# A change to a kernel

A Trainium2 kernel in Tile for eight cores. Each change is traced through the code before it is run; then its result is given, and at the end why.

## The inputs

From the reference program:

~~~python
D_MODEL = 1024
BATCH = 1
SEQ = 1024
DEPTH = 1
HEAD_DIM = 64
A_HEADS = 4
A_VDIM = 2 * HEAD_DIM
B_HEADS = 8
B_KV_HEADS = 2
B_WINDOW = 128
C_HEADS = 8
C_KV_HEADS = 2
CMP_BLOCK = 32
CMP_STRIDE = 16
CMP_HIDDEN = 256
SEL_BLOCK = 64
N_SELECT = 16
C_WINDOW = 512
MIX_WIDTH = B_HEADS * HEAD_DIM
N_BRANCH = 3
D_FF = 4 * D_MODEL
NUM_BUCKETS = 32
MAX_DISTANCE = 128
TOTAL_HEADS = A_HEADS + B_HEADS + C_HEADS
Q_BLOCK = 128
SEL_Q_BLOCK = 64
NEG_INF = -1e30
FORCE_BONUS = 1e4
EPS = 1e-6
SPLIT_SIZES = (
    A_HEADS * 2 * HEAD_DIM,
    A_HEADS * 2 * HEAD_DIM,
    A_HEADS * A_VDIM,
    B_HEADS * HEAD_DIM,
    B_KV_HEADS * HEAD_DIM,
    B_KV_HEADS * HEAD_DIM,
    C_HEADS * HEAD_DIM,
    6 * C_KV_HEADS * HEAD_DIM,
    C_HEADS * 3,
    N_BRANCH * D_MODEL,
)
IN_COLS = sum(SPLIT_SIZES)
kernel_name = 'hybrid_gated_diffattn_swa_nsa'
_drawn_inputs = setup_float32
def setup_float32(seed: int = 0) -> dict:
    key = jax.random.key(0)
    ks = jax.random.split(key, 17)
    def nrm(k, shape, scale):
        return jax.random.normal(k, shape, jnp.float32) * scale
    return {
        'x': nrm(ks[0], (BATCH, SEQ, D_MODEL), 1.0),
        'w_in': nrm(ks[1], (DEPTH, D_MODEL, IN_COLS), D_MODEL ** -0.5),
        'qk_gain': 1.0 + nrm(ks[2], (DEPTH, 8, HEAD_DIM), 0.1),
        'diff_lambda': nrm(ks[3], (DEPTH, 4, HEAD_DIM), 0.1),
        'diff_subln': 1.0 + nrm(ks[4], (DEPTH, A_VDIM), 0.1),
        'sinks': nrm(ks[5], (DEPTH, B_HEADS), 0.5),
        'cmp_pos': nrm(ks[6], (DEPTH, 2, CMP_BLOCK, HEAD_DIM), 0.5),
        'cmp_w1': nrm(ks[7], (DEPTH, 2, CMP_BLOCK * HEAD_DIM, CMP_HIDDEN), (CMP_BLOCK * HEAD_DIM) ** -0.5),
        'cmp_w2': nrm(ks[8], (DEPTH, 2, CMP_HIDDEN, HEAD_DIM), CMP_HIDDEN ** -0.5),
        'w_branch': nrm(ks[9], (DEPTH, N_BRANCH, MIX_WIDTH, D_MODEL), MIX_WIDTH ** -0.5),
        'w_out': nrm(ks[10], (DEPTH, D_MODEL, D_MODEL), D_MODEL ** -0.5),
        'norm_mix': 1.0 + nrm(ks[11], (DEPTH, D_MODEL), 0.1),
        'norm_mlp': 1.0 + nrm(ks[12], (DEPTH, D_MODEL), 0.1),
        'w_up': nrm(ks[13], (DEPTH, D_MODEL, D_FF), D_MODEL ** -0.5),
        'w_down': nrm(ks[14], (DEPTH, D_FF, D_MODEL), D_FF ** -0.5),
        'rel_bias': nrm(ks[15], (NUM_BUCKETS, TOTAL_HEADS), 0.5),
    }
def setup_float32(seed=0):
    import zlib
    import numpy as np
    out = dict(_drawn_inputs(seed))
    spreads = {}
    factors = {'diff_lambda': 8.0, 'sinks': 8.0}
    for name, (base, spread) in spreads.items():
        noise = np.random.default_rng([zlib.crc32(name.encode()), seed]).standard_normal(out[name].shape)
        drawn = base * np.exp(spread * noise) if base else spread * noise
        out[name] = __import__('jax').numpy.asarray(drawn.astype(out[name].dtype))
    for name, factor in factors.items():
        out[name] = (out[name] * factor).astype(out[name].dtype)
    return out
def setup_inputs():
    return {k: jnp.asarray(v).astype(jnp.bfloat16) for k, v in setup_float32(0).items()}
~~~

## The kernel

This version passes the check below. Parts that the changes do not touch are left out, as marked.

~~~python
import contextlib
import math
import ml_dtypes
import numpy as np
import concourse.bass as bass
import concourse.tile as tile
from concourse import mybir
BF = mybir.dt.bfloat16
F32 = mybir.dt.float32
ALU = mybir.AluOpType
ACT = mybir.ActivationFunctionType
AX = mybir.AxisListType
GROUPS = [list(range(8))]
NEG = -1e30
EPS = 1e-6
LAM_INIT = 0.8 - 0.6 * math.exp(0.0)
SAFE = 60.0
VS, VW, F1 = 384, 449, 514
VA, VB = 0, 129
DEPTH = 3
def input_shard_spec():
    return {"x": (None, ("core_a", "core_b", "hbm"), None)}
def _bucket(n):
    n = np.maximum(n, 0)
    nf = np.maximum(n, 1).astype(np.float32)
    large = 16 + (np.log(nf / np.float32(16)) / np.float32(math.log(8.0)) * 16).astype(np.int32)
    return np.where(n < 16, n, np.minimum(large, 31))
# ... lines 28 to 42 left out
def _onehot():
# ... lines 44 to 46 left out
    for j in range(383):
        for s in range(2):
            if not (dist[j] >= 0 and (s == 0 or dist[j] < 128)):
                out[32, s, j] = 1.0
                continue
# ... lines 52 to 55 left out
def _bc(ap, shape):
    return ap.broadcast_to(list(shape))
def kernel(tc, ins, outs):
# ... lines 59 to 65 left out
    gdram = nc.dram_tensor("gband", [40, 384], BF)
    es = contextlib.ExitStack()
    with es:
# ... lines 69 to 77 left out
        def S():
            return ps_s.tile([128, 1024], F32, name="s", tag="s")
        def T():
            return ps_s.tile([128, 1024], BF, name="t", tag="s")
        def O():
            return ps_o.tile([128, 512], F32, name="o")
        def G():
            return ps_g.tile([128, 512], F32, name="g")
        def TG():
            return ps_g.tile([128, 1024], BF, name="tg", tag="g")
        slots = [wp.tile([128, 4096], BF, name=f"w{i}") for i in range(12)]
        def W(slot):
            return slots[slot] if slot < 12 else hall[:].rearrange("p r k t -> p (r k t)")[:, 4096:8192]
        def view(t, a, b):
            return t[:, 0:a * b].rearrange("p (a b) -> p a b", b=b)
# ... lines 93 to 95 left out
        def gld(out, in_, free=False):
            d = nc.sync.dma_start(out=out, in_=in_)
            if not free:
                if recent and (len(recent) >= depth[0] or recent[0] in hold):
                    tc.add_manual_dep(d.ins, recent[max(0, len(recent) - depth[0])].ins.name, mybir.DependencyInfo(mybir.DependencyClass.Sync, mybir.DependencyReason.DATA), reason="short queue")
                recent.append(d)
            return d
        def wload(src, slot, free=False):
            _, a, b = src.shape
            v = view(W(slot), a, b)
            for h in range(2):
                sl = slice(h * a // 2, (h + 1) * a // 2)
                gld(v[:, sl], src[:, sl], free)
            return v
        def cols(c0, n):
            return w_in[:, :, c0:c0 + n]
        xt = big.tile([128, 1024], BF, name="xt")
        zone1 = big.tile([128, 1552], BF, name="zone1")
        zone2 = big.tile([128, 1024], BF, name="zone2")
        ptc = big.tile([64, 1024], BF, name="ptc")
        hT = big.tile([128, 8, 128], BF, name="hT")
        zx = big.tile([128, 1024], F32, name="zx")
        gld(xt[:], x, True)
        gains = cp.tile([128, 8, 64], BF, name="gains")
        gld(gains[:], ins["qk_gain"][0:1].broadcast_to([128, 8, 64]), True)
        prm = cp.tile([1, 648], BF, name="prm")
        gld(prm[:, 0:640], ins["rel_bias"][:, :].rearrange("a b -> (a b)").unsqueeze(0), True)
        gld(prm[:, 640:648], ins["sinks"][0:1, :], True)
        gmix = cp.tile([128, 1024], BF, name="gmix")
        gld(gmix[:], ins["norm_mix"][0:1, :].broadcast_to([128, 1024]), True)
        cst = cp.tile([128, 2048], BF, name="cst")
# ... lines 127 to 129 left out
        rb = cp.tile([33, 20], BF, name="rb")
# ... lines 131 to 135 left out
        sink = cp.tile([128, 1], BF, name="sink")
        gld(sink[:], ins["sinks"][0:1, bass.ds(pid, 1)].broadcast_to([128, 1]), True)
        subT = cp.tile([128, 1], BF, name="subT")
        cpos = cp.tile([32, 2, 64], BF, name="cpos")
        cw2 = cp.tile([128, 2, 2, 64], BF, name="cw2")
        dlam = cp.tile([128, 4, 64], BF, name="dlam")
# ... lines 142 to 145 left out
        band = cp.tile([20, 2, 384], BF, name="band")
# ... lines 147 to 150 left out
        hank = [cp.tile([128, 256], BF, name=nm) for nm in ("hA", "hB", "hC")]
# ... lines 152 to 155 left out
        def load_c():
            for o, c0, n in ((256, (pid // 2) * 128 + 1024, 128), (384, (pid // 4) * 64 + 2176, 64), (448, pid * 3 + 3584, 3)):
                gld(wab[:, :, o:o + n], w_in[:, :, bass.ds(c0, n)])
            gld(gdram[:, :].rearrange("(h s) u -> h s u", s=2), band[:], True)
            wload(cols(2304, 512), 0)
            for t, row in zip(hank, ((pid // 2) * 2, (pid + 4) * 2 + 1, (pid + 12) * 2)):
                g0 = gdram[bass.ds(row, 1), 0:256]
                gld(t[:], bass.AP(g0.tensor, g0.offset, [[1, 128], [1, 256]]), True)
            wload(cols(2816, 512), 1)
            wload(cols(3328, 256), 2)
        def load_mid():
            gld(dlam[:], ins["diff_lambda"][0:1].broadcast_to([128, 4, 64]), True)
            gld(subT[:], ins["diff_subln"][0:1].rearrange("a p -> p a"), True)
            gld(cpos[:], ins["cmp_pos"][0].rearrange("a b c -> b a c"), True)
            gld(cw2[:], ins["cmp_w2"][0].rearrange("a (k p) d -> p a k d", p=128), True)
            for n in range(3):
                gld(wmg[:, :, n * 128:(n + 1) * 128], w_in[:, :, bass.ds(pid * 128 + (3608 + n * 1024), 128)])
            gld(cst[:, 384:2048], cdram[:, 384:2048], True)
            gld(gmix[:], ins["norm_mlp"][0:1].broadcast_to([128, 1024]), True)
            for hv in range(2):
                for a in range(2):
                    gld(cw1[hv][a * 64:(a + 1) * 64], ins["cmp_w1"][0, a, hv * 1024:(hv + 1) * 1024].rearrange("(j d) h -> d j h", d=64))
        epst = cp.tile([128, 1], F32, name="epst")
        nc.vector.memset(epst[:], EPS)
        onet = cp.tile([128, 1], F32, name="onet")
        nc.vector.memset(onet[:], 1.0)
        mhalf = cp.tile([128, 8], F32, name="mhalf")
        nc.vector.memset(mhalf[:], -0.5)
        def rstd_of(ss, n, d, m=128):
            ln = sm.tile([128, n], F32, name="ln")
            nc.scalar.activation(ln[0:m], ss, ACT.Ln, scale=1.0 / d, bias=epst[0:m])
            rs = sm.tile([128, n], F32, name="rs")
            nc.scalar.activation(rs[0:m], ln[0:m], ACT.Exp, scale=-0.5)
            return rs
        def rms_T(src, g):
            junk = wk.tile([128, 1024], BF, name="junk", tag="h")
            ss = sm.tile([128, 1], F32, name="ss")
            nc.scalar.activation(junk[:], src, ACT.Square, accum_out=ss[:])
            rs = rstd_of(ss[:], 1, 1024)
            h = wk.tile([128, 1024], BF, name="h", tag="h")
# ... lines 196 to 202 left out
        gcomb = cp.tile([128, 5, 64], F32, name="gcomb")
        for i, (a, b) in enumerate(((0, 1), (2, 3), (4, 5), (4, 6), (4, 7))):
            nc.vector.scalar_tensor_tensor(out=gcomb[:, i, :], in0=gains[:, a, :], scalar=0.125, in1=gains[:, b, :], op0=ALU.mult, op1=ALU.mult)
        bnd = sm.tile([1, 4], F32, name="bnd")
# ... lines 207 to 212 left out
        flag = cp.tile([1, 1], mybir.dt.int32, name="flag")
        nc.vector.tensor_scalar(out=flag[:], in0=bnd[:, 0:1], scalar1=SAFE, scalar2=None, op0=ALU.is_le)
        rms_T(xt[:], gmix[:])
        hall = big.tile([128, 8, 8, 128], BF, name="hall")
# ... lines 217 to 219 left out
        def proj(w, n):
            p = G()
            for k in range(8):
                nc.tensor.matmul(p[:, 0:n], hT[:, k, :], w[:, k, 0:n], start=(k == 0), stop=(k == 7))
            return p
        src1 = big.tile([128, 8, F1], BF, name="src1")
        stk = zone2[:, 0:512].rearrange("p (a g d) -> p a g d", a=2, g=2)
        def head_rstd(p, nh):
            sq = wk.tile([128, 512], F32, name="sq", tag="sq", bufs=3)
            nc.scalar.activation(sq[:, 0:nh * 64], p, ACT.Square)
            ss = sm.tile([128, 8], F32, name="ssq")
            nc.vector.tensor_reduce(ss[:, 0:nh], sq[:, 0:nh * 64].rearrange("p (h d) -> p h d", d=64), AX.X, ALU.add)
            return rstd_of(ss[:, 0:nh], nh, 64)
        def qnorm(p, nh, dst):
            rs = head_rstd(p, nh)
            nc.vector.tensor_tensor(dst, p.rearrange("p (h d) -> p h d", d=64), _bc(rs[:].unsqueeze(2), [128, nh, 64]), ALU.mult)
        def knorm(p, dst, gi):
            t = wk.tile([128, 2, 64], F32, name="kn", tag="kn")
            qnorm(p, 2, t[:])
            nc.vector.tensor_tensor(dst, t[:], _bc(gcomb[:, gi, :].unsqueeze(1), [128, 2, 64]), ALU.mult)
        def dup(dst, src, g):
            nc.scalar.copy(dst, _bc(src.unsqueeze(1), [128, 4, 64]))
        dst1 = big.tile([128, 8, F1], BF, name="dst1")
        def sparse():
            stg = wk.tile([128, 8, 128], BF, name="stg", tag="h")
# ... lines 245 to 275 left out
        ebt = [cp.tile([128, 256], BF, name="eb" + nm) for nm in "ABC"]
        eA, eB, eC = ebt
        nlam = cp.tile([128, 1], F32, name="nlam")
        esk = cp.tile([128, 5], F32, name="esk")
        cgate = cp.tile([128, 8, 3], F32, name="cgate")
        one1 = cp.tile([1, 1], F32, name="one1")
        gk = cp.tile([128, 1], F32, name="gk")
        subT8 = cp.tile([128, 1], F32, name="subT8")
        qkab = big.tile([128, 2048], BF, name="qkab")
# ... lines 285 to 289 left out
        vc = cp.tile([64, 65], BF, name="vc")
        nc.vector.memset(vc[:], 1.0)
        kcT = cp.tile([64, 64], BF, name="kcT")
        posT = cp.tile([128, 32], BF, name="posT")
        src2 = big.tile([128, 8, 448], BF, name="src2")
        src2c = big.tile([128, 8, 192], BF, name="src2c")
        dst2 = src1[:].rearrange("p s f -> p (s f)")[:, 0:3584].rearrange("p (r f) -> p r f", r=8)
        dst2c = big.tile([128, 8, 192], BF, name="dst2c")
        def bands():
            nc.vector.memset(one1[:], 1.0)
            pg = O()
            nc.tensor.matmul(pg[:, 0:1], gcomb[0:1, 0:2, :].rearrange("p a b -> p (a b)"), one1[:], start=True, stop=True)
            nc.vector.tensor_copy(gk[:], pg[:, 0:1])
            nc.gpsimd.tensor_scalar_mul(xt[:], xt[:], 2.0)
        def ebands():
            for eb, hk in zip(ebt, hank):
                pb = O()
                nc.tensor.matmul(pb[:, 0:256], anti, hk[:], start=True, stop=True)
                nc.scalar.activation(eb[:], pb[:, 0:256], ACT.Exp)
            nc.vector.memset(esk[:], 0.0)
            nc.vector.memset(esk[:, 2:3], 1e-35)
            nc.scalar.activation(esk[:, 1:2], sink[:], ACT.Exp)
        def lam():
            lt = wk.tile([128, 2, 64], F32, name="lt", bufs=1)
            lv = dlam[:].rearrange("p (a b) d -> p a b d", b=2)
            nc.vector.tensor_tensor(lt[:], lv[:, :, 0, :], lv[:, :, 1, :], ALU.mult)
            ls = sm.tile([128, 2], F32, name="ls")
            nc.vector.tensor_reduce(ls[:], lt[:], AX.X, ALU.add)
            nc.scalar.activation(ls[:], ls[:], ACT.Exp)
            nc.vector.tensor_tensor(nlam[:], ls[:, 1:2], ls[:, 0:1], ALU.subtract)
            nc.vector.tensor_scalar_add(nlam[:], nlam[:], -LAM_INIT)
            nc.vector.tensor_scalar_mul(subT8[:], subT[:], 1.0 - LAM_INIT)
        def warm(n):
            p = G()
            for _ in range(n):
                nc.tensor.matmul(p[:, 0:384], ident, cst[:, 0:384], start=True, stop=True)
        def project_qk(fill):
            p = [S(), S()]
            def main(tt, hf):
                for k in range(8):
                    nc.tensor.matmul(p[tt][:, hf * 512:(hf + 1) * 512], wab[:, k, tt * 128:(tt + 1) * 128], hall[:, hf * 4:(hf + 1) * 4, k, :], start=(k == 0), stop=(k == 7))
            def norm(tt, hf):
                c = slice(hf * 512, (hf + 1) * 512)
                dst = (qab, kab)[tt]
                sq = wk.tile([128, 512], BF, name="sqt", tag="th")
                nc.scalar.activation(sq[:], p[tt][:, c], ACT.Square)
                ms = O()
                nc.tensor.matmul(ms[:], ones64, sq[:], start=True, stop=True)
                rt = wk.tile([128, 512], F32, name="rt", tag="sq", bufs=3)
                nc.scalar.activation(rt[:], ms[:], ACT.Ln, bias=epst[:])
                nc.scalar.activation(rt[:], rt[:], ACT.Exp, scale=-0.5)
                if tt == 0:
                    nc.vector.tensor_tensor(dst[:, c], p[tt][:, c], rt[:], ALU.mult)
                else:
                    nc.vector.scalar_tensor_tensor(out=dst[:, c], in0=p[tt][:, c], scalar=gk[:], in1=rt[:], op0=ALU.mult, op1=ALU.mult)
            main(0, 0)
            main(1, 0)
            norm(0, 0)
            main(0, 1)
            norm(1, 0)
            main(1, 1)
            norm(0, 1)
            fill()
            norm(1, 1)
        def project_v(r):
            p = G()
            for j in range(2):
                for k in range(8):
                    nc.tensor.matmul(p[:, j * 196:j * 196 + 195], hall[:, r + j, k, :], wab[:, k, 256:451], start=(k == 0), stop=(k == 7))
            pv = p[:, 0:392].rearrange("p (j c) -> p j c", c=196)
            nc.vector.tensor_copy(vab[:, r:r + 2, VA:VA + 128], pv[:, :, 0:128])
            nc.scalar.copy(vab[:, r:r + 2, VB:VB + 64], pv[:, :, 128:192])
            nc.vector.tensor_copy(cgate[:, r:r + 2, :], pv[:, :, 192:195])
        def sparse_gates():
            nc.scalar.activation(cgate[:], cgate[:], ACT.Tanh, scale=0.5)
            nc.vector.tensor_scalar(out=cgate[:], in0=cgate[:], scalar1=0.5, scalar2=0.5, op0=ALU.mult, op1=ALU.add)
        def gates(n, hf):
            p = G()
            for k in range(8):
                nc.tensor.matmul(p[:], wmg[:, k, n * 128:(n + 1) * 128], hall[:, hf * 4:(hf + 1) * 4, k, :], start=(k == 0), stop=(k == 7))
            sl = slice(hf * 4, (hf + 1) * 4)
            dst = src2c[:, sl, 64:192] if n == 2 else src2[:, sl, 192 + n * 128:320 + n * 128]
            nc.scalar.activation(dst, p[:].rearrange("p (r t) -> p r t", t=128), ACT.Tanh, scale=0.5)
        pins = {}
        def pin(op):
            old = pins.pop(op.ins.engine, None)
            if old is not None:
                old.close()
            s = contextlib.ExitStack()
            s.enter_context(tc.issue_after(op.ins))
            pins[op.ins.engine] = s
        def unpin():
            for s in pins.values():
                s.close()
            pins.clear()
        def compress_in():
            pposT = TG()
            nc.tensor.transpose(pposT[:, 0:32], cpos[:].rearrange("p a d -> p (a d)"), ident[0:32, 0:32])
            nc.vector.tensor_copy(posT[:], pposT[:, 0:32])
            xc = src1[:].rearrange("p s f -> p (s f)")[:, 0:2048].rearrange("p (j n) -> p j n", n=64)
            flat = src1[:].rearrange("p s f -> p (s f)")
            tok = dst1[:, :, 256:384].rearrange("p r (n j) -> p r n j", j=16)
            for hf in range(2):
                o_ = flat[:, hf * 1023:hf * 1023 + 1024].rearrange("p (j r n) -> p r n j", r=8, n=8)
                pos = posT[:, hf * 16:(hf + 1) * 16].unsqueeze(1).unsqueeze(1)
                last = nc.vector.tensor_tensor(o_, tok, _bc(pos, [128, 8, 8, 16]), ALU.add)
            pin(last)
            return xc
        def compress(xc):
            u = wk.tile([128, 4, 64], F32, name="gu", tag="sq", bufs=3)
            sp = S()
            pos_ = [sp[:, 0:512], sp[:, 512:1024]]
            for hf in range(2):
                for jj in range(32):
                    for a in range(2):
                        last = nc.tensor.matmul(pos_[a][:, hf * 64:hf * 64 + 63], cw1[jj // 16][a * 64:(a + 1) * 64, jj % 16, hf * 128:(hf + 1) * 128],
                                                xc[a * 64:(a + 1) * 64, jj, 0:63], start=(jj == 0), stop=(jj == 31))
            pin(last)
            raw = sp[:].rearrange("p (a h n) -> p a h n", a=2, n=64)[:, :, 0:2, 0:63]
            u2 = wk.tile([128, 4, 64], F32, name="gu2", tag="sq", bufs=3)
            u3 = wk.tile([128, 4, 64], F32, name="gu3", tag="sq", bufs=3)
            gel = wk.tile([128, 4, 64], BF, name="gel", bufs=1)
            uv = u[:].rearrange("p (a h) n -> p a h n", a=2)[:, :, :, 0:63]
            u2v = u2[:].rearrange("p (a h) n -> p a h n", a=2)[:, :, :, 0:63]
            u3v = u3[:].rearrange("p (a h) n -> p a h n", a=2)[:, :, :, 0:63]
            gv = gel[:].rearrange("p (a h) n -> p a h n", a=2)[:, :, :, 0:63]
            nc.vector.tensor_copy(uv, raw)
            nc.scalar.activation(u2v, raw, ACT.Square)
            nc.vector.scalar_tensor_tensor(out=u3v, in0=u2v, scalar=1.0 / 0.044715, in1=uv, op0=ALU.add, op1=ALU.mult)
            nc.scalar.activation(u3v, u3v, ACT.Tanh, scale=0.044715 * math.sqrt(2.0 / math.pi))
            nc.vector.scalar_tensor_tensor(out=gv, in0=u3v, scalar=1.0, in1=uv, op0=ALU.add, op1=ALU.mult)
            return gel
        def compress_out(gel):
            pk = G()
            for a in range(2):
                for hf in range(2):
                    nc.tensor.matmul(pk[0:63, a * 64:(a + 1) * 64], gel[:, 2 * a + hf, 0:63], cw2[:, a, hf, :], start=(hf == 0), stop=(hf == 1))
            kcv = wk.tile([64, 128], F32, name="kcv", bufs=1)
            nc.vector.tensor_scalar_mul(kcv[0:63, :], pk[0:63, 0:128], 0.5)
            nc.vector.tensor_copy(vc[0:63, 0:64], kcv[0:63, 64:128])
            ksq = wk.tile([64, 64], F32, name="ksq", bufs=1)
            kss = sm.tile([64, 1], F32, name="kss")
            nc.scalar.activation(ksq[0:63, :], pk[0:63, 0:64], ACT.Square, scale=0.5, accum_out=kss[0:63, :])
            nc.vector.tensor_scalar(out=kss[0:63, :], in0=kss[0:63, :], scalar1=1.0 / 64, scalar2=EPS, op0=ALU.mult, op1=ALU.add)
            krs = sm.tile([64, 1], F32, name="krs")
            nc.gpsimd.tensor_tensor(krs[0:63, :], kss[0:63, :], mhalf[0:63, 0:1], ALU.pow)
            kcn = wk.tile([64, 64], BF, name="kcn", bufs=1)
            nc.vector.scalar_tensor_tensor(out=kcn[0:63, :], in0=kcv[0:63, 0:64], scalar=krs[0:63, :], in1=gcomb[0:63, 2, :], op0=ALU.mult, op1=ALU.mult)
            return kcn
        def compress_key(kcn):
            pt = TG()
            nc.tensor.transpose(pt[0:64, 0:63], kcn[0:63, :], ident[0:63, 0:63])
            nc.vector.tensor_copy(kcT[:, 0:63], pt[0:64, 0:63])
        def qT(kind, a, b):
            if kind in "AB":
                r = 0 if kind == "A" else 64
                return qab[r:r + 64, a * 128:b * 128]
            r = 0 if kind == "S" else 64
            return dst1[r:r + 64, a:b, 0:128]
        def kT(kind, a, b):
            if kind in "AB":
                r = 0 if kind == "A" else 64
                return kab[r:r + 64, a * 128:b * 128]
            r = 0 if kind == "S" else 64
            return dst1[r:r + 64, a:b, 128:256]
        def vV(kind, kb, v0, dv):
            return (vab if kind in "AB" else dst1)[:, kb, v0:v0 + dv]
        def load_wb():
            return [wload(ins["w_branch"][0, n].rearrange("(k p) c -> p k c", p=128), (11, 0, 1)[n]) for n in range(3)]
        def load_wo(i):
            return wload(ins["w_out"][0].rearrange("(k p) c -> p k c", p=128)[:, :, i * 512:(i + 1) * 512], 2 + i)
        SU = (7, 8, 9, 10, 4, 5, 6, 12)
        SD = (11, 0, 1, 2, 7, 8, 9, 3)
        def load_wu(i):
            return wload(ins["w_up"][0].rearrange("(k p) c -> p k c", p=128)[:, :, i * 512:(i + 1) * 512], SU[i])
        def load_wd(i):
            hf, k = divmod(i, 4)
            return wload(ins["w_down"][0][k * 1024:(k + 1) * 1024, hf * 512:(hf + 1) * 512].rearrange("(k p) c -> p k c", p=128), SD[i])
        def exchange(dst, src):
            with tc.collective(replica_groups=GROUPS, shared_outs=[dst], sems=1) as cc:
                inc = cc.remote_dma_broadcast_einops(dst, src, remote_sem=cc.sems[0], rearrange="R p S f -> S p R f")
                cc.wait_inc(cc.sems[0], inc, acquire=[dst])
        def send_ab():
            exchange(dst2, src2[:])
        mix = view(zone1, 12, 128)
        mixT = view(qkab, 12, 128)
        def turn_mix(q, e):
            pt = TG()
            for j in range(4):
                c = slice(j * 128, (j + 1) * 128)
                if q == 0:
                    nc.tensor.transpose(pt[:, c], mix[:, j, :], ident)
                    continue
                for h in range(2):
                    src = dst2[:, 2 * j + h, 128:192] if q == 1 else dst2c[:, 2 * j + h, 0:64]
                    nc.tensor.transpose(pt[h * 64:(h + 1) * 64, c], src, ident)
            return e(mixT[:, q * 4:(q + 1) * 4].rearrange("p a b -> p (a b)"), pt[:, 0:512])
        def turn_a():
            turn_mix(0, lambda o_, i_: nc.scalar.activation(o_, i_, ACT.Copy, scale=subT8[:]))
        st = {}
        def mix_1():
            oa = wk.tile([128, 4, 128], F32, name="oa", tag="sq", bufs=3)
            d2 = dst2.rearrange("p (h c) f -> p h c f", c=2)
            op = nc.vector.scalar_tensor_tensor(out=oa[:], in0=d2[:, :, 1, 0:128], scalar=nlam[:], in1=d2[:, :, 0, 0:128], op0=ALU.mult, op1=ALU.add)
            pin(op)
            st["oa"] = oa
        def mix_2():
            oa = st["oa"]
            oss = sm.tile([128, 4], F32, name="oss")
            for h in range(4):
                junk = wk.tile([128, 128], BF, name="junk4", tag="th")
                op = nc.scalar.activation(junk[:], oa[:, h, :], ACT.Square, accum_out=oss[:, h:h + 1])
            pin(op)
            nc.vector.tensor_scalar(out=oss[:], in0=oss[:], scalar1=1.0 / 128, scalar2=EPS, op0=ALU.mult, op1=ALU.add)
            ors = sm.tile([128, 4], F32, name="ors")
            nc.gpsimd.tensor_tensor(ors[:], oss[:], mhalf[:, 0:4], ALU.pow)
            st["ors"] = ors
        def mix_3():
            oa, ors = st["oa"], st["ors"]
            for h in range(4):
                op = nc.scalar.activation(mix[:, h, :], oa[:, h, :], ACT.Copy, scale=ors[:, h:h + 1])
            pin(op)
        def attend_plain():
            spans = {"A": (0, eA, 8), "B": (64, eB, 2), "S": (0, eC, 8), "W": (64, eC, 5)}
            def blocks(kind, order):
                return [(kind, i, kb) for i in order for kb in range(i, max(-1, i - spans[kind][2]), -1)]
            def tiles(x, y):
                x, y, made = list(x), list(y), []
                while x or y:
                    lo = [(b, c * 128) for c, b in enumerate(x[:4])]
                    x = x[4:]
                    src = y or x
                    hi = [(b, 512 + c * 128) for c, b in enumerate(src[:4])]
                    del src[:4]
                    made.append((lo, hi))
                return made
            where = {}
            def step(lohi):
                lo, hi = lohi
                sp = S()
                pt = rp.tile([128, 1024], BF, name="pt")
                at = {}
                for x in range(4):
                    for part in lohi:
                        if x < len(part):
                            (kind, i, kb), c = part[x]
                            nc.tensor.matmul(sp[:, c:c + 128], kT(kind, kb, kb + 1), qT(kind, i, i + 1), start=True, stop=True, skip_group_check=True)
                            where[kind, i, kb] = (pt, c)
                            at[c] = (kind, i, kb)
                nlo, nhi = len(lo) * 128, len(hi) * 128
                if nlo == 512 or not nhi:
                    spans_ = [(0, nlo + nhi)]
                else:
                    spans_ = [(0, nlo), (512, 512 + nhi)]
                for a, b in spans_:
                    if b > a:
                        nc.scalar.activation(pt[:, a:b], sp[:, a:b], ACT.Exp)
                done = set()
                for c in sorted(at):
                    kind, i, kb = at[c]
                    if c in done:
                        continue
                    eb = spans[kind][1]
                    if kb == i:
                        n = 2 if at.get(c + 128) == (kind, i, i - 1) else 1
                        nc.vector.tensor_tensor(pt[:, c:c + n * 128], pt[:, c:c + n * 128], eb[:, 0:n * 128], ALU.mult)
                        if n == 2:
                            done.add(c + 128)
                    elif kb == i - 1:
                        nc.vector.tensor_tensor(pt[:, c:c + 128], pt[:, c:c + 128], eb[:, 128:256], ALU.mult)
                    elif kind == "W" and kb == i - 4:
                        nc.vector.tensor_tensor(pt[:, c:c + 128], pt[:, c:c + 128], cst[:, 512:640], ALU.mult)
            def weighted(po, kind, i, c0, v, v0, dv):
                lo = max(0, i + 1 - spans[kind][2])
                for kb in range(i, lo - 1, -1):
                    pt, c = where[kind, i, kb]
                    nc.tensor.matmul(po[:, c0:c0 + dv], pt[:, c:c + 128], v[:, kb, v0:v0 + dv], start=(kb == i), stop=(kb == lo), skip_group_check=True)
            def finish_ab(i0):
                po = O()
                for j in range(2):
                    weighted(po, "A", i0 + j, j * 194, vab, VA, 129)
                    weighted(po, "B", i0 + j, j * 194 + 129, vab, VB, 65)
                pv = po[:, 0:388].rearrange("p (j c) -> p j c", c=194)
                rs = sm.tile([128, 2, 2], F32, name="rs2")
                nc.vector.tensor_tensor(rs[:], pv[:, :, 128:194:65], _bc(esk[:, 0:2].unsqueeze(1), [128, 2, 2]), ALU.add)
                nc.vector.reciprocal(rs[:], rs[:])
                nc.vector.tensor_tensor(src2[:, i0:i0 + 2, 0:128], pv[:, :, 0:128], _bc(rs[:, :, 0:1], [128, 2, 128]), ALU.mult)
                nc.vector.tensor_tensor(src2[:, i0:i0 + 2, 128:192], pv[:, :, 129:193], _bc(rs[:, :, 1:2], [128, 2, 64]), ALU.mult)
            def finish_c(i0):
                po = O()
                for j in range(2):
                    i, b = i0 + j, j * 195
                    weighted(po, "S", i, b + 65, dst1, VS, 65)
                    weighted(po, "W", i, b + 130, dst1, VW, 65)
                    mm = nc.tensor.matmul(po[:, b:b + 65], ptc[0:63, i * 128:(i + 1) * 128], vc[0:63, :], start=True, stop=True, skip_group_check=True)
                if i0 == 0:
                    pin(mm)
                pv = po[:, 0:390].rearrange("p (j b c) -> p j b c", j=2, b=3)
                rs = sm.tile([128, 2, 3], F32, name="rs3")
                nc.vector.tensor_tensor(rs[:], pv[:, :, :, 64], _bc(esk[:, 2:5].unsqueeze(1), [128, 2, 3]), ALU.add)
                nc.vector.reciprocal(rs[:], rs[:])
                nc.vector.tensor_tensor(rs[:], rs[:], cgate[:, i0:i0 + 2, :], ALU.mult)
                t = wk.tile([128, 2, 3, 64], F32, name="ct", tag="sq", bufs=3)
                nc.vector.tensor_tensor(t[:], pv[:, :, :, 0:64], _bc(rs[:].unsqueeze(3), [128, 2, 3, 64]), ALU.mult)
                nc.vector.tensor_tensor(t[:, :, 0], t[:, :, 0], t[:, :, 1], ALU.add)
                return nc.vector.tensor_tensor(src2c[:, i0:i0 + 2, 0:64], t[:, :, 0], t[:, :, 2], ALU.add)
            def compressed():
                sp = S()
                for h in range(2):
                    nc.tensor.matmul(sp[0:63, h * 512:(h + 1) * 512], kcT[:, 0:63], dst1[0:64, h * 4:(h + 1) * 4, 0:128], start=True, stop=True, skip_group_check=True)
                nc.scalar.activation(ptc[0:63, :], sp[0:63, :], ACT.Exp)
                nc.vector.tensor_tensor(ptc[0:63, :], ptc[0:63, :], cst[0:63, 1024:2048], ALU.mult)
            warm(8)
            project_qk(lambda: (project_v(0), project_v(2)))
            ab = tiles(blocks("A", range(8)), blocks("B", range(8)))
            cc_ = tiles(blocks("S", range(7, -1, -1)), blocks("W", range(7, -1, -1)))
            sparse()
            ebands()
            project_v(4)
            project_v(6)
            depth[0] = 2
            load_wb()
            load_wo(0)
            depth[0] = 3
            load_wo(1)
            for i in range(4):
                load_wu(i)
            lam()
            step(ab[0])
            step(ab[1])
            step(ab[2])
            finish_ab(0)
            gates(0, 0)
            step(ab[3])
            finish_ab(2)
            gates(0, 1)
            step(ab[4])
            xc = compress_in()
            gates(1, 0)
            gel = compress(xc)
            load_wu(4)
            step(ab[5])
            finish_ab(4)
            step(ab[6])
            kcn = compress_out(gel)
            gates(1, 1)
            step(cc_[0])
            finish_ab(6)
            send_ab()
            compress_key(kcn)
            sparse_gates()
            step(cc_[1])
            compressed()
            step(cc_[2])
            gates(2, 0)
            step(cc_[3])
            finish_c(6)
            step(cc_[4])
            mix_1()
            step(cc_[5])
            mix_2()
            gates(2, 1)
            step(cc_[6])
            finish_c(4)
            step(cc_[7])
            mix_3()
            step(cc_[8])
            turn_mix(1, nc.vector.tensor_copy)
            turn_a()
            pin(finish_c(2))
            recent[:] = [finish_c(0)]
            hold[:] = recent
            pin(recent[0])
            load_wu(5)
            load_wu(6)
            load_wu(7)
            unpin()
        def attend_max():
            turn = [0]
            ring = W(10)
            project_qk(lambda: None)
            sparse()
            ebands()
            load_wb()
            load_wo(0)
            for i in range(3):
                load_wu(i)
            lam()
            for r in range(0, 8, 2):
                project_v(r)
            sparse_gates()
            load_wo(1)
            compress_key(compress_out(compress(compress_in())))
            load_wu(4)
            load_wu(5)
            for n in range(3):
                for hf in range(2):
                    gates(n, hf)
            load_wu(6)
            load_wu(7)
            def scores(i, kind, lo, hk, far_mask):
                nk = (i + 1 - lo) * 128
                sp = S()
                q = qT(kind, i, i + 1)
                mm = []
                for b0 in range(lo, i + 1, 4):
                    b1 = min(b0 + 4, i + 1)
                    c0 = (b0 - lo) * 128
                    mm.append((sp[:, c0:c0 + (b1 - b0) * 128], q, kT(kind, b0, b1), c0 // 512))
                for kb in (i - 1, i):
                    if kb < lo:
                        continue
                    c0 = (kb - lo) * 128
                    hcol = 128 if kb == i - 1 else 0
                    mm.append((sp[:, c0:c0 + 128], hk[:, hcol:hcol + 128], anti, c0 // 512))
                if far_mask:
                    mm.append((sp[:, 0:128], ident, cst[:, 384:512], 0))
                mm.sort(key=lambda m: m[3])
                for j, (o_, l_, r_, bank) in enumerate(mm):
                    first = j == 0 or mm[j - 1][3] != bank
                    last = j == len(mm) - 1 or mm[j + 1][3] != bank
                    nc.tensor.matmul(o_, l_, r_, start=first, stop=last, skip_group_check=True)
                return sp, nk
            def softmax_pv(sp, nk, vfn, dv, extra_max=None):
                nm = sm.tile([128, 1], F32, name="nm")
                nc.vector.tensor_reduce(nm[:], sp[:, 0:nk], AX.X, ALU.max, negate=True)
                if extra_max is not None:
                    nc.vector.tensor_tensor(nm[:], nm[:], extra_max, ALU.min)
                pr = ring[:, turn[0] * 1024:(turn[0] + 1) * 1024]
                rs = sm.tile([128, 1], F32, name="rsum")
                nc.scalar.activation(pr[:, 0:nk], sp[:, 0:nk], ACT.Exp, bias=nm[:], accum_out=rs[:])
                pt = T()
                nb = (nk + 127) // 128
                for b in range(nb):
                    w = min(128, nk - b * 128)
                    nc.tensor.transpose(pt[0:w, b * 128:(b + 1) * 128], pr[:, b * 128:b * 128 + w], ident)
                pT = ring[:, 2048 + turn[0] * 1024:3072 + turn[0] * 1024]
                turn[0] = (turn[0] + 1) % 2
                w = min(128, nk)
                nc.vector.tensor_copy(pT[0:w, 0:nb * 128], pt[0:w, 0:nb * 128])
                po = O()
                for b in range(nb):
                    nc.tensor.matmul(po[:, 0:dv], pT[0:w, b * 128:(b + 1) * 128], vfn(b), start=(b == 0), stop=(b == nb - 1))
                return po, rs, nm
            nsink = cp.tile([128, 1], F32, name="nsink")
            nc.vector.tensor_scalar_mul(nsink[:], sink[:], -1.0)
            for i in range(8):
                sp, nk = scores(i, "A", 0, hA, False)
                po, rs, _ = softmax_pv(sp, nk, lambda b: vab[:, b, VA:VA + 128], 128)
                ri = sm.tile([128, 1], F32, name="ri")
                nc.vector.reciprocal(ri[:], rs[:])
                nc.vector.tensor_scalar_mul(src2[:, i, 0:128], po[:, 0:128], ri[:])
                lo = max(0, i - 1)
                sp, nk = scores(i, "B", lo, hB, False)
                po, rs, nm = softmax_pv(sp, nk, lambda b: vab[:, lo + b, VB:VB + 64], 64, nsink[:])
                es_ = sm.tile([128, 1], F32, name="es")
                nc.scalar.activation(es_[:], sink[:], ACT.Exp, bias=nm[:])
                nc.vector.tensor_tensor(es_[:], es_[:], rs[:], ALU.add)
                ri = sm.tile([128, 1], F32, name="ri")
                nc.vector.reciprocal(ri[:], es_[:])
                nc.vector.tensor_scalar_mul(src2[:, i, 128:192], po[:, 0:64], ri[:])
                gt = sm.tile([128, 3], F32, name="gt")
                nc.vector.tensor_copy(gt[:], cgate[:, i, :])
                sp = S()
                nc.tensor.matmul(sp[:, 0:63], dst1[0:64, i, 0:128], kcT[:, 0:63], start=True, stop=False, skip_group_check=True)
                nc.tensor.matmul(sp[:, 0:63], ident, cst[:, 640 + 56 - 8 * i:640 + 56 - 8 * i + 63], start=False, stop=True, skip_group_check=True)
                po, rs, _ = softmax_pv(sp, 63, lambda b: vc[0:63, 0:64], 64)
                ri = sm.tile([128, 1], F32, name="ri")
                nc.vector.reciprocal(ri[:], rs[:])
                nc.vector.tensor_tensor(ri[:], ri[:], gt[:, 0:1], ALU.mult)
                if i == 0:
                    nc.vector.tensor_tensor(ri[:], ri[:], cst[:, 759:760], ALU.mult)
                acc = wk.tile([128, 64], F32, name="acc")
                nc.vector.tensor_scalar_mul(acc[:], po[:, 0:64], ri[:])
                sp, nk = scores(i, "S", 0, hC, False)
                po, rs, _ = softmax_pv(sp, nk, lambda b: dst1[:, b, VS:VS + 64], 64)
                ri = sm.tile([128, 1], F32, name="ri")
                nc.vector.reciprocal(ri[:], rs[:])
                nc.vector.tensor_tensor(ri[:], ri[:], gt[:, 1:2], ALU.mult)
                nc.vector.scalar_tensor_tensor(out=acc[:], in0=po[:, 0:64], scalar=ri[:], in1=acc[:], op0=ALU.mult, op1=ALU.add)
                lo = max(0, i - 4)
                sp, nk = scores(i, "W", lo, hC, i >= 4)
                po, rs, _ = softmax_pv(sp, nk, lambda b: dst1[:, lo + b, VW:VW + 64], 64)
                ri = sm.tile([128, 1], F32, name="ri")
                nc.vector.reciprocal(ri[:], rs[:])
                nc.vector.tensor_tensor(ri[:], ri[:], gt[:, 2:3], ALU.mult)
                nc.vector.scalar_tensor_tensor(out=src2c[:, i, 0:64], in0=po[:, 0:64], scalar=ri[:], in1=acc[:], op0=ALU.mult, op1=ALU.add)
            load_wu(3)
            send_ab()
            mix_1()
            mix_2()
            mix_3()
            turn_mix(1, nc.vector.tensor_copy)
            turn_a()
            unpin()
        eng = [mybir.EngineType.PE, mybir.EngineType.Activation, mybir.EngineType.DVE, mybir.EngineType.SP, mybir.EngineType.Pool]
        val = {e: nc.values_load(flag[:, 0:1], engines=[e], min_val=0, max_val=1) for e in eng}
        for arm in tc.Switch(val, 2):
            recent.clear()
            hold.clear()
            depth[0] = DEPTH
            load_c()
            load_mid()
            bands()
            (attend_max if arm == 0 else attend_plain)()
            exchange(dst2c[:], src2c[:])
            wb = [view(W(i), 4, 1024) for i in (11, 0, 1)]
            wo = [view(W(2 + i), 8, 512) for i in range(2)]
            wu = [view(W(i), 8, 512) for i in SU]
            wd = [view(W(i), 8, 512) for i in SD]
            yacc = view(zx, 8, 128)
            for r in range(0, 8, 2):
                p = O()
                for j in range(2):
                    for n in range(2):
                        o_ = p[:, (j * 2 + n) * 128:(j * 2 + n + 1) * 128]
                        for k in range(4):
                            nc.tensor.matmul(o_, wb[n][:, k, (r + j) * 128:(r + j + 1) * 128], mixT[:, n * 4 + k, :], start=(k == 0), stop=(k == 3))
                t = wk.tile([128, 2, 2, 128], F32, name="yt", tag="sq", bufs=3)
                pv = p[:].rearrange("p (j n t) -> p j n t", j=2, n=2)
                for n, g in ((0, dst2[:, r:r + 2, 192:320]), (1, dst2[:, r:r + 2, 320:448])):
                    nc.vector.scalar_tensor_tensor(out=t[:, :, n], in0=g, scalar=1.0, in1=pv[:, :, n], op0=ALU.add, op1=ALU.mult)
                nc.vector.tensor_tensor(yacc[:, r:r + 2, :], t[:, :, 0], t[:, :, 1], ALU.add)
            turn_mix(2, nc.scalar.copy)
            yT = view(zone2, 8, 128)
            for r in range(0, 8, 2):
                p = (O, G)[r // 2 % 2]()
                for j in range(2):
                    for k in range(4):
                        nc.tensor.matmul(p[:, j * 128:(j + 1) * 128], wb[2][:, k, (r + j) * 128:(r + j + 1) * 128], mixT[:, 8 + k, :], start=(k == 0), stop=(k == 3))
                t = wk.tile([128, 2, 128], F32, name="yt", tag="sq", bufs=3)
                nc.vector.scalar_tensor_tensor(out=t[:], in0=dst2c[:, r:r + 2, 64:192], scalar=1.0, in1=p[:, 0:256].rearrange("p (j t) -> p j t", j=2), op0=ALU.add, op1=ALU.mult)
                nc.vector.tensor_tensor(yT[:, r:r + 2, :], t[:], yacc[:, r:r + 2, :], ALU.add)
            load_wd(0)
            load_wd(1)
            load_wd(2)
            x2 = zx
            h2 = wk.tile([128, 1024], BF, name="h2", tag="h")
            ss2 = sm.tile([128, 2], F32, name="ss2")
            pt = T()
            for hf in range(2):
                p = G()
                c = slice(hf * 512, (hf + 1) * 512)
                nc.tensor.matmul(p[:], ident, xt[:, c], start=True, stop=False)
                for k in range(8):
                    nc.tensor.matmul(p[:], yT[:, k, :], wo[hf][:, k, :], start=False, stop=(k == 7))
                for q in range(2):
                    d = slice(hf * 512 + q * 256, hf * 512 + (q + 1) * 256)
                    nc.vector.scalar_tensor_tensor(out=h2[:, d], in0=p[:, q * 256:(q + 1) * 256], scalar=0.5, in1=gmix[:, d], op0=ALU.mult, op1=ALU.mult)
                    for k in range(hf * 4 + q * 2, hf * 4 + q * 2 + 2):
                        nc.tensor.transpose(pt[:, k * 128:(k + 1) * 128], h2[:, k * 128:(k + 1) * 128], ident)
                    k = hf * 4 + q * 2
                    (nc.scalar.copy, nc.vector.tensor_copy)[q](hT[:, k:k + 2].rearrange("p a b -> p (a b)"), pt[:, d])
                nc.scalar.activation(x2[:, c], p[:], ACT.Copy, scale=0.5)
                junk = wk.tile([128, 512], BF, name="junk2", tag="th")
                nc.scalar.activation(junk[:], p[:], ACT.Square, scale=0.5, accum_out=ss2[:, hf:hf + 1])
            load_wd(3)
            load_wd(7)
            rs2 = sm.tile([128, 1], F32, name="rs2m")
            nc.vector.tensor_tensor(rs2[:], ss2[:, 0:1], ss2[:, 1:2], ALU.add)
            nc.vector.tensor_scalar(out=rs2[:], in0=rs2[:], scalar1=1.0 / 1024, scalar2=EPS, op0=ALU.mult, op1=ALU.add)
            nc.vector.reciprocal(rs2[:], rs2[:])
            aT = hall[:].rearrange("p r k t -> p (r k) t")[:, 0:32]
            for i in range(8):
                p = (O, G)[i % 2]()
# ... lines 855 to 857 left out
                rl = wk.tile([128, 512], BF, name="rl", tag="th")
# ... lines 859 to 863 left out
            evs = [W(4 + q // 2)[:, q % 2 * 2048:(q % 2 + 1) * 2048].rearrange("p (r f) -> p r f", r=8) for q in range(4)]
            with tc.collective(replica_groups=GROUPS, shared_outs=evs, sems=len(pieces)) as cc:
                for qt, (c0, n) in enumerate(pieces):
                    c, b = c0 % 512, c0 // 512
# ... lines 868 to 880 left out
~~~

## The check

Each version is built for the chip and then run in the instruction-level simulator with its race detector on. The run must end, and the outputs must be finite and agree with the reference within bounds. A version can fail by a data race, a semaphore race, a deadlock, NaN or inf, wrong values, a read of memory that it has not written, or a refusal by the build. The simulator fills memory that was never written with NaN and refuses most reads of bytes that still belong to an earlier tile. Tile gives a tile its slot at its first write; tiles of one tag take their slots in the order in which the code first writes them, while other ready work may be reordered; a deadlock over slots is found when the kernel is built.

## Change 1, to the kernel above

~~~diff
--- before.py
+++ after.py
@@ -499,7 +499,6 @@
             for h in range(4):
                 junk = wk.tile([128, 128], BF, name="junk4", tag="th")
                 op = nc.scalar.activation(junk[:], oa[:, h, :], ACT.Square, accum_out=oss[:, h:h + 1])
-            pin(op)
             nc.vector.tensor_scalar(out=oss[:], in0=oss[:], scalar1=1.0 / 128, scalar2=EPS, op0=ALU.mult, op1=ALU.add)
             ors = sm.tile([128, 4], F32, name="ors")
             nc.gpsimd.tensor_tensor(ors[:], oss[:], mhalf[:, 0:4], ALU.pow)
@@ -508,7 +507,6 @@
             oa, ors = st["oa"], st["ors"]
             for h in range(4):
                 op = nc.scalar.activation(mix[:, h, :], oa[:, h, :], ACT.Copy, scale=ors[:, h:h + 1])
-            pin(op)
         def attend_plain():
             spans = {"A": (0, eA, 8), "B": (64, eB, 2), "S": (0, eC, 8), "W": (64, eC, 5)}
             def blocks(kind, order):
@@ -521,6 +519,8 @@
                     src = y or x
                     hi = [(b, 512 + c * 128) for c, b in enumerate(src[:4])]
                     del src[:4]
+                    while x and len(hi) < 4:
+                        hi.append((x.pop(0), 512 + len(hi) * 128))
                     made.append((lo, hi))
                 return made
             where = {}
@@ -645,18 +645,18 @@
             step(cc_[3])
             finish_c(6)
             step(cc_[4])
+            step(cc_[5])
+            step(cc_[6])
             mix_1()
-            step(cc_[5])
+            step(cc_[7])
+            gates(2, 1)
             mix_2()
-            gates(2, 1)
-            step(cc_[6])
             finish_c(4)
-            step(cc_[7])
+            step(cc_[8])
             mix_3()
-            step(cc_[8])
             turn_mix(1, nc.vector.tensor_copy)
             turn_a()
-            pin(finish_c(2))
+            finish_c(2)
             recent[:] = [finish_c(0)]
             hold[:] = recent
             pin(recent[0])
~~~

### Trace

1. The diff, hunk by hunk.
 - `mix_2`: drops `pin(op)` after the four ACT squares.
 - `mix_3`: drops `pin(op)` after the four ACT copies into `mix`.
 - `tiles`: a new `while` fills a short `hi` from `x`; it touches columns 512..1023 of the `S()` tile (its second PSUM bank), `pt` and `where`.
 - `attend_plain`: `mix_1`, `gates(2, 1)`, `mix_2`, `finish_c(4)` and `mix_3` move against steps cc_[5]..cc_[8]; tags `pt`, `sq`, `g`, `s`.
 - `pin(finish_c(2))` becomes a bare call.

2. The lost ACT pins. `tc.issue_after` only adds NoSync order on one engine. Data edges remain: `oss` to the DVE scaling, to the Pool `pow`, to `ors`, to the copies, to `turn_a`. None was carried by a pin. The DVE pin from `mix_1` now lasts until `pin(recent[0])`, which closes it. No data wait is lost.

3. Block counts. A has 36, B 15, S 36, W 5+5+5+5+4+3+2+1 = 30.
 - ab: tiles 0..2 take A0-11 and B0-11. Tile 3 takes lo A12-15, hi B12-14, now plus A16; `len(hi)` is 3 before the append, so its column is 896. Tile 4: A17-20 and A21-24. Tile 5: A25-28 and A29-32. Tile 6: A33-35. That is still seven tiles, matching ab[0..6].
 - cc: tiles 0..6 take 28 of each. Tile 7: S28-31, W28, W29, now S32 and S33 at 768 and 896. Tile 8: S34, S35. That is still nine.

4. Exp and masks. Tile 7 has `nlo` 512 and `nhi` 512, so the span is 0..1024, all written. ab tile 6 covers 0..384 and cc tile 8 covers 0..256. A16 is (5,4), so the `kb == i - 1` branch masks it. S33 is (1,1), `at.get(1024)` is None, n = 1; S34 is (1,0) in tile 8 and is masked alone. A28 (7,7) at 384 meets A29 (7,6) at 512: n = 2 over contiguous columns. The values are right.

5. Are the `where` entries made before use? `finish_ab(4)` reads A10-20 (tiles 2..4) and B7-10, after ab[5]. `finish_c(4)` reads S15-25 (tiles 3..6) and W10-19, after cc_[7]. `finish_c(2)` reads S26-32 (tiles 6, 7) and W20-26; `finish_c(0)` reads S33-35 and W27-29, after cc_[8]. Every key exists.

6. Do the `pt` slots suffice? After `finish_c(6)`, tile 2 still holds W10-11. At cc_[7], tiles 2..7 are live: six. Earlier, cc_[0] is written before `finish_ab(6)` while ab tiles 2..6 are live: also six. The pool's `bufs` line is left out, but the peak does not rise.

7. Tag `sq` has three slots. `oa` is held from `mix_1` to `mix_3`, with only `finish_c(4)`'s `ct` between; that fits. `gates(2, 1)` and `turn_mix` still follow each other on tag `g`.

8. PSUM banks inside `step`. `kT` and `qT` give A and S rows 0..63, B and W rows 64..127: K = 64 matmuls on two row tiles. Formerly each bank of one `sp` took a single row tile: lo always rows 0..63, hi either all B/W or all A/S. Now tile 3's bank 1 takes B14 (rows 64..127), then A16 (rows 0..63). Tile 7's bank 1 takes W29, then S32. Both write all four quadrants of that bank.

9. Does anything order them? Issue order in tile 7 is S28, W28, S29, W29, S30, S32, S31, S33. Between W29 and S32 stands only S30, on row tile 0 and in bank 0. All are PE instructions into one tile, so queue order is all there is; no wait stands between them. The Trainium skill's PSUM page says different row tiles may not access one bank at the same time, that software must synchronise them, and that such writes raise a collision.

10. Does S30 close it? S32 shares rows with S30 and must stream after it, and S30 issues after W29. The TensorE page gives matmuls of different row groups as concurrent, with starts and ends in program order. With 128 columns each, W29 probably finishes streaming before S32 begins. That is timing: S30 waits neither for W29's completion nor for its PSUM write. `compress` places its two row halves in separate banks, `pos_[a]`, so nothing there covers the mix. The suspicion stays open.

11. Weighing. Values, keys, masks, slots and pins all close. The remaining fault is two row tiles writing one PSUM bank without a wait, first met in ab[3] (B14 against A16) and again in cc_[7]. It follows from the fixed block lists and is there on every schedule; the spacing through S30 is the reason it might go unreported. The forecast is a PSUM bank conflict, reported as a race.

Verdict before the run: it fails with a data race (chance of passing: 40 in 100).

### Result

The version failed with a data race.

~~~text
concourse.bass_interp.WorkerRaceCondition: Worker process crashed during simulation: 1 (exit code 1), 2 (exit code 1), 3 (exit code 1), 4 (exit code 1), 5 (exit code 1), 6 (exit code 1), 7 (exit code 1), 8 (exit code 1)
Worker 1 raised bass_rust.PsumBankConflict: PSUM bank conflict (core 0): PE WRITE(s_2837) and the earlier PE WRITE(s_2837) both use PSUM bank 1, partitions 0-31, and nothing orders them: the earlier instruction is PE instruction #317 and engine PE is only synchronized with PE instructions through #259. PSUM collision: two Tensor Engine matmuls from different row tiles (stationary operands at SBUF partitions 64 and 0, tiling mode 64x128) write the same PSUM bank quadrant (partitions 0-127 and 0-127) without ordering. The PE array runs different row tiles of one tiling mode concurrently; on trn2 [cut]
Prior Instruction I-2844 :  PE Matmult out=[dt.float32@s_2837_set+768:[[1024, 128], [1, 128]]] in=[dt.bfloat16@qkab_235_set+131968:[[2048, 64], [1, 128]], dt.bfloat16@qkab_235_set+132864:[[2048, 64], [1, 128]]] start_tensor_calc=True stop_tensor_calc=True tile_size=(64, 128) tile_position=(64, 0) ldweights=False  update:S[PE_88]+=2 layer=timed_kernel
Current Instruction I-2846 :  PE Matmult out=[dt.float32@s_2837_set+896:[[1024, 128], [1, 128]]] in=[dt.bfloat16@qkab_235_set+640:[[2048, 64], [1, 128]], dt.bfloat16@qkab_235_set+1536:[[2048, 64], [1, 128]]] start_tensor_calc=True stop_tensor_calc=True tile_size=(64, 128) tile_position=(0, 0) ldweights=False  update:S[PE_88]++1 layer=timed_kernel
Prior Instruction Traceback:
File "kernel.py", line 794, in kernel
(attend_max if arm == 0 else attend_plain)()
File "kernel.py", line 623, in attend_plain
step(ab[3])
File "kernel.py", line 536, in step
nc.tensor.matmul(sp[:, c:c + 128], kT(kind, kb, kb + 1), qT(kind,
~~~

## Trying a fix

Steps 8 and 9 found it. In ab[3], prior I-2844 is B14 at `s_2837` column 768, row tile 64; current I-2846 is A16 at 896, row tile 0. Both fill bank 1; PE is synchronized through #259, not #317. The added `while` mixes them, also in cc_[7].

~~~diff
--- before.py
+++ after.py
@@ -520,6 +520,4 @@
                     hi = [(b, 512 + c * 128) for c, b in enumerate(src[:4])]
                     del src[:4]
-                    while x and len(hi) < 4:
-                        hi.append((x.pop(0), 512 + len(hi) * 128))
                     made.append((lo, hi))
                 return made
~~~

Each bank of `sp` again takes one row tile. `lo` is already full whenever the fill would act, so no legal fill is lost. Tile counts stay seven and nine; S32 moves to cc_[8], still before `finish_c(2)`. The reordered steps and dropped pins stay. At cc_[7] six `pt` tiles live, as at cc_[0]. The risk is that the moved `mix_1` and `mix_2`, which the first fault kept from running, hide a second fault; the data edges make that unlikely. Chance of passing: 88 in 100.

The patched version passed the check.

By the code each bank of `sp` is back on one row tile, and the run shows that the reordered steps and dropped pins pass with it; the patched version was not run on a chip. The patch cures the fault by taking the two-list mix out of both ab[3] and cc_[7], without adding a wait. It gives up the change's filling of a short `hi`, which saved no tile: the counts are seven and nine either way.

## Why change 1 failed

The rule that decides is on the Trainium skill's PSUM page: different row tiles may not write one bank at the same time, and software must order them. Before the change `hi` was drawn from one list, which kept each bank on one row tile. Chip harm is unclear: the skill measured overlapping writes of this kind as error 1004, but whether these two, with A15 between them, overlap was not run.

The trace in hindsight. The forecast was right. Step 8 decided it, by setting the row tiles of B14 and A16 in bank 1 of tile 3; step 9 found only queue order between such writes. The counts recompute: 36, 15, 36 and 30 blocks, seven and nine tiles, six live `pt` tiles, columns 768 and 896.

Step 10's "W29 probably finishes streaming before S32 begins" rested on a timing guess. The result settles only that the checker does not accept issue spacing as order; in the pair it reported, the spacing matmul is A15. Step 6 argued from an unchanged peak of six without the left-out `bufs` line. The patched version keeps the reordered steps and the same peak, and its pass shows that the slots suffice there. Its pass also bears out step 2 on the dropped pins and step 7 on tag `sq`.

To carry over. When a change packs score blocks from two lists into one PSUM tile, write down each matmul's stationary start partition per bank: writes from two row tiles of one tiling mode to the same quadrants of one bank need a wait or an explicit drain between them, or separate banks, and an intervening matmul on the same queue is not a wait.
